# A change to a kernel

A Trainium2 kernel in raw Bass. Each change is traced through the code before it is run; then its result is given, and at the end why.

## The inputs

From the reference program:

~~~python
D_MODEL = 1024
BATCH = 1
SEQ = 256
DEPTH = 1
DEC_BATCH = 8
DEC_SEQ = 8
PAST_LEN = 2048
PAGE_SIZE = 128
SSD_INNER = 2 * D_MODEL
SSD_HEAD_DIM = 64
SSD_HEADS = SSD_INNER // SSD_HEAD_DIM
SSD_STATE = 128
SSD_GROUPS = 4
SSD_HPG = SSD_HEADS // SSD_GROUPS
CONV_K = 4
CONV_DIM = SSD_INNER + 2 * SSD_GROUPS * SSD_STATE
SSD_CHUNK = 128
GLA_HEADS = 4
GLA_KEY_DIM = D_MODEL // 2
GLA_VAL_DIM = D_MODEL
GLA_DK = GLA_KEY_DIM // GLA_HEADS
GLA_DV = GLA_VAL_DIM // GLA_HEADS
GLA_GATE_RANK = 16
GLA_TAU = 16.0
GLA_CHUNK = 64
N_EXPERTS = 16
N_EXPERT_GROUPS = 4
EXPERTS_PER_GROUP = N_EXPERTS // N_EXPERT_GROUPS
TOP_K = 2
EXPERT_FF = D_MODEL // 2
EPS = 1e-6
IN_SIZES = (SSD_INNER, CONV_DIM, SSD_HEADS, GLA_KEY_DIM, GLA_KEY_DIM, GLA_VAL_DIM, GLA_VAL_DIM,
            GLA_GATE_RANK, D_MODEL, D_MODEL)
IN_DIM = sum(IN_SIZES)
IN_OFFSETS = tuple(int(o) for o in np.cumsum(IN_SIZES)[:-1])
kernel_name = "hybrid_ssd_gla_moe_adaln_step"
~~~

The reference program's inputs, by name, type and shape:

~~~text
x_prompt: float32 [1, 256, 1024]
x_sample: float32 [8, 8, 1024]
c_prompt: float32 [1, 1024]
c_sample: float32 [8, 1024]
state_conv: float32 [1, 8, 3, 3072]
state_ssm: float32 [1, 8, 32, 64, 128]
state_gla: float32 [1, 8, 4, 128, 256]
w_ada: float32 [1, 1024, 6144]
b_ada: float32 [1, 6144]
norm1_w: float32 [1, 1024]
w_in: float32 [1, 1024, 10288]
conv_w: float32 [1, 4, 3072]
conv_b: float32 [1, 3072]
dt_bias: float32 [1, 32]
a_log: float32 [1, 32]
d_skip: float32 [1, 32]
ssd_norm_w: float32 [1, 2048]
w_ssd_br: float32 [1, 2048, 1024]
gla_gate_up: float32 [1, 16, 512]
gla_gate_b: float32 [1, 512]
gla_norm_w: float32 [1, 256]
w_gla_br: float32 [1, 1024, 1024]
merge_b: float32 [1, 2048]
w_out: float32 [1, 1024, 1024]
norm2_w: float32 [1, 1024]
w_router: float32 [1024, 16]
router_bias: float32 [16]
w_exp_gate: float32 [1, 16, 1024, 512]
w_exp_up: float32 [1, 16, 1024, 512]
w_exp_down: float32 [1, 16, 512, 1024]
final_norm_w: float32 [1024]
~~~

## The kernel

This version passes the check below. Parts that the changes do not touch are left out, as marked.

~~~python
from contextlib import ExitStack
import numpy as np
import concourse.bass as bass
from concourse import mybir
ALU = mybir.AluOpType
ACT = mybir.ActivationFunctionType
AX = mybir.AxisListType
F32 = mybir.dt.float32
U8 = mybir.dt.uint8
P = 128
D = 1024
KT = D // P
NP_, NS, ST = 256, 8, 8
NSAMP = NS * ST
T = NP_ + NSAMP
NSEQ = 1 + NS
QUAD = 32
# ... lines 18 to 32 left out
TAU = 16.0
# ... lines 34 to 47 left out
C_QS = C_EPS + 1
C_ID = C_QS + NSEQ
# ... lines 50 to 65 left out
def weight_order():
# ... lines 67 to 71 left out
    for i, c in enumerate(p2):
# ... lines 73 to 91 left out
N_CHUNK = len(ORDER)
F_SLOT = [5, 9, 14, 18]
N2 = 32
ROUTER_OS = 26
ROUTER_LOGITS = 2
# ... lines 97 to 104 stand in the diff
WIDE = BLOCKS * P
LEAD = R - 2
def build(nc, d):
    ctx = ExitStack()
    with ctx:
        def sb(name, shape, dt=F32):
            return ctx.enter_context(nc.sbuf_tensor(name, shape, dt))
# ... lines 112 to 118 left out
        hFw = sb("hF", [P, KT * T + 2 * ST])
        hF = hFw[:, 0:KT * T].rearrange("p (k t) -> p k t", t=T)
# ... lines 121 to 133 left out
        mod = sb("mod", [P, 48, NSEQ])
        modA = sb("modA", [P, KT, NSEQ])
        cF = sb("cF", [P, KT, NSEQ])
        scF = sb("scF", [P, KT, QUAD])
        rst = sb("rst", [P, T])
        cvs = sb("cvs", [P, NCONV, NS * 3])
# ... lines 140 to 146 left out
        G_SIZE = 9900
        G = sb("G", [P, G_SIZE])
# ... lines 149 to 153 left out
            def take(self, *dims, part=P):
                n = int(np.prod(dims))
                a = self.region[0:part, self.at:self.at + n]
                self.at += n
                assert self.at <= self.width, (self.at, self.width)
                if len(dims) == 2:
                    a = a.rearrange("p (a b) -> p a b", a=dims[0])
                if len(dims) == 3:
                    a = a.rearrange("p (a b c) -> p a b c", a=dims[0], b=dims[1])
                return a
# ... lines 164 to 183 left out
        tmpx.at = 14 * T
# ... lines 185 to 187 left out
        sn = ssd.take(2, NS, P)
        so = ssd.take(2, NS, P)
# ... lines 190 to 202 left out
        EB = prc.take(NS, HEADS)
        dtm = prc.take(NS, HEADS)
# ... lines 205 to 207 left out
        moe = Carve(G, G_SIZE)
        gbF = moe.take(KT, T)
        rs4 = moe.take(GROUPS, T)
        late = Carve(G, 6656)
        xT = late.take(3, D)
        gT = late.take(2, D)
        wT = late.take(D)
        gsx = late.take(KT, NSAMP)
        moe.at = late.width
        ssq = moe.take(3)
        spare = moe.take(1)
        combF = moe.take(3 * P)
        cpsS = moe.take(NSEQ)
# ... lines 221 to 228 stand in the diff
        pair = moe.take(3 * EG, 6)
        gsc = moe.take(3, EG)
        geq = moe.take(3, EG)
        gone = moe.take(3, EG)
        mx = moe.take(3, 1)
        mx2 = moe.take(3, 1)
        mb = moe.take(3, E)
        eq = moe.take(3, E)
        o12 = moe.take(6, E)
        o1, o2 = o12[:, 0:3], o12[:, 3:6]
        os_ = moe.take(4, E)
        pos = moe.take(3, 3 * E)
        comb = pos[:, 2]
        picks = moe.take(3, 3 * E)
        sel = moe.take(TOP, 9)
        cnt = moe.take(E)
        cin = moe.take(E)
        mf = moe.take(E + 1)
        meta = sb("meta", [P, E + 1], mybir.dt.int32)
        idx = sb("idx", [P, TOP, 6], mybir.dt.uint32)
        wr = sb("wr", [P, KT, QUAD])
        rb = sb("rb", [P, E])
        combB = xsF
        hT = regA[:, 2560:5632].rearrange("p (a c) -> p a c", a=3)
# ... lines 253 to 257 left out
        hF_ = hF[:, :, :].rearrange("p k t -> p (k t)")
        yE = hF_[:, 0:2 * 2 * WIDE].rearrange("p (v c) -> p v c", v=2)
        actT = hF_[:, 4 * WIDE:5 * WIDE].rearrange("p (k c) -> p k c", k=BLOCKS)
        xs01 = hF_[:, 0:2 * D].rearrange("p (a c) -> p a c", a=2)
# ... lines 262 to 275 left out
        pj = [ps("pjA"), ps("pjB")]
# ... lines 277 to 279 left out
        ident = cst[:, C_ID:C_ID + P]
        upper = cst[:, C_U:C_U + P]
        after = cst[:, C_R:C_R + P]
# ... lines 283 to 295 left out
        quads = cst[:, C_QS:C_QS + NSEQ]
        quads_e = cst[:, C_QE:C_QE + E]
        TT = [(0, P, P), (P, 2 * P, P), (NP_, T, NSAMP)]
# ... lines 299 to 315 left out
        s_rst = sem("s_rst")
# ... lines 317 to 321 left out
        s_mod = sem("s_mod")
# ... lines 323 to 400 left out
        s_rqc = sem("s_rqc")
        s_rtp = sem("s_rtp")
        s_rta = sem("s_rta")
# ... lines 404 to 415 left out
        s_ht = sem("s_ht")
        s_htc = sem("s_htc")
# ... lines 418 to 502 left out
        def _(sp):
# ... lines 504 to 622 left out
            with sp.If(few(sp)):
# ... lines 624 to 626 left out
                sp.dma_start(hT, d["xd"][2 * P:XROWS, :].rearrange("(a p) c -> p a c", p=P)).then_inc(s_xe[1], 16)
# ... lines 628 to 653 left out
            for t, (c0, c1, rows) in enumerate(TT):
                sp.wait_ge(s_f, t + 1)
                sp.dma_start(d["y"][c0:c1, :], hT[0:rows, t, :]).then_inc(s_out, 16)
# ... lines 657 to 663 left out
        def _(pe):
# ... lines 665 to 676 left out
            def ada(i, out):
                w = chunk(i)
                for k in range(KT):
                    q = k % 4 * QUAD
                    mm = pe.matmul(out[q:q + QUAD, 0:256], scF[:, k, :], w[:, k, :], start=(k < 4), stop=(k >= 4),
                                   tile_position=(0, q), skip_group_check=True)
# ... lines 683 to 685 left out
            def ada_turn(c, out):
                pe.wait_ge(s_adc, c + 1)
                for half in range(2):
                    mm = pe.matmul(out[:, half * NSEQ:(half + 1) * NSEQ],
                                      (adaS[:, c % 2, :] if c >= 8 else ada0[:, c % 4, :])[:, half * P:half * P + P],
                                   quads, start=True, stop=True)
# ... lines 692 to 711 left out
            for k in range(KT):
                q = k % 4 * QUAD
                mm = pe.matmul(b[1][q:q + QUAD, 0:T], wgl[:, k, :], hF[:, k, :], start=(k < 4), stop=(k >= 4),
                               tile_position=(0, q), skip_group_check=True)
# ... lines 716 to 736 left out
            def level(j):
# ... lines 738 to 747 left out
                left, right = (kF[:, hd, :], qF[:, hd, :]) if lv == 0 else (buf, buf)
                if size == 256:
                    pe.matmul(bank[:, 0:P], left[:, 0:P], right[:, P:2 * P], start=True, stop=True).then_inc(s_gp, 1)
# ... lines 751 to 763 left out
            def gla_read(hd):
# ... lines 765 to 767 left out
                for c in range(4):
                    mm = pe.matmul(b[4][QUAD * c:QUAD * c + QUAD, :], qg[:, 2 * ST * c:2 * ST * c + QUAD],
                                   sgi[:, 2 * c:2 * c + 2, :].rearrange("p a c -> p (a c)"), start=True, stop=True,
                                   tile_position=(0, QUAD * c))
# ... lines 772 to 793 left out
            def gla_state(hd, r):
# ... lines 795 to 798 left out
                for i in range(2):
                    rows = slice(QUAD * i, QUAD * i + QUAD)
                    mm = pe.matmul(b[2 + i], kds[rows, :], vm[rows, r, :], start=True, stop=True,
                                   tile_position=(QUAD * i, 0))
# ... lines 803 to 839 left out
            def b_turn(t):
# ... lines 841 to 845 left out
                for g in range(GROUPS):
# ... lines 847 to 849 left out
                    for c0, win in windows(bcFw, g):
                        mm = pe.matmul(b[0][c0:c0 + QUAD, g * P:g * P + P], win, ident, start=True, stop=True,
                                       tile_position=(0, c0))
                mm.then_inc(s_btr, 1)
            def cb(g):
# ... lines 855 to 859 left out
                for c0, win in windows(bcFw, g):
                    pe.matmul(b[3][c0:c0 + QUAD, NP_:T], win, bcF[:, 4 + g, NP_:T], start=True, stop=True,
                              tile_position=(0, c0))
# ... lines 863 to 866 left out
            for s in range(N2):
# ... lines 868 to 873 left out
                if s % 2:
                    pe.wait_ge(s_mod, 1 + s // 2)
# ... lines 876 to 912 left out
            def x_turn(q):
# ... lines 914 to 921 left out
                for c0, win in windows(xsFw, q):
                    mm = pe.matmul(b[0][c0:c0 + QUAD, 2 * P:3 * P], win, ident, start=True, stop=True,
                                   tile_position=(0, c0))
# ... lines 925 to 941 left out
            for q in range(PAIRS):
# ... lines 943 to 964 left out
                for j in range(2):
                    pe.matmul(b[4][:, NP_:T], yS[:, q % 2, j, :], pick[:, j, :], start=False, stop=True,
                              skip_group_check=True)
# ... lines 968 to 971 left out
                else:
                    pe.wait_ge(s_cbc, 3)
                    pe.wait_ge(s_mod, 17)
                for c in range(4):
                    rows = slice(QUAD * c, QUAD * c + QUAD)
                    mm = pe.matmul(upd[c][:, 0:2 * P], bT[rows, 2, g * P:g * P + P],
                                   xd[rows, 3:5, :].rearrange("p a c -> p (a c)"), start=True, stop=True,
                                   tile_position=(QUAD * c, 0))
# ... lines 980 to 1008 left out
            pe.wait_ge(s_mod, 17)
            for k in range(KT):
                q = k % 4 * QUAD
                mm = pe.matmul(b[0][q:q + QUAD, 0:NSEQ], wr[:, k, :], mod[:, 24 + k, :], start=(k < 4), stop=(k >= 4),
                               tile_position=(0, q), skip_group_check=True)
# ... lines 1014 to 1024 left out
            def square_sum(t):
                pe.wait_ge(s_sq, t + 1)
                mm = pe.matmul(b[0][:, 0:T], ones, rs4[:, 2 + t % 2, :], start=(t == 0), stop=(t == KT - 1),
                               skip_group_check=True)
                mm.then_inc(s_nss, 1)
            def router(ks):
                for k in ks:
                    pe.wait_ge(s_hk, 2 * k + 2)
                    q = k % 4 * QUAD
# ... lines 1034 to 1061 stand in the diff
                for half in range(2):
                    t = 2 * c + half
                    if c:
                        pe.wait_ge(s_mxv, 24 + 3 * (t - 2) + 2)
                    tile(w, half, gbF, 0, True, True)
# ... lines 1067 to 1074 left out
            router((4, 5, 6))
            square_sum(7)
            router((7,)).then_inc(s_rtq, 1)
            turn_u(0)
            pe.wait_ge(s_nsd, 2)
# ... lines 1080 to 1103 stand in the diff
            pe.matmul(ranks, upper, flat_os, start=True, stop=True)
            for t in range(1, 4):
                mm = pe.matmul(ranks[:, t * E:], ones, flat_os[:, 0:(4 - t) * E], start=False, stop=True,
                               skip_group_check=True)
            mm.then_inc(s_rank, 1)
            pe.wait_ge(s_htc, 6)
            pe.wait_ge(s_gsx, 1)
            for n in range(12):
                if n >= 4:
                    pe.wait_ge(s_tmc, n - 3)
                bank = (b[4], b[5], pj[0], pj[1])[n % 4]
                for k in range(4):
                    f = 4 * (n % 2) + k
                    if n < 6:
                        c0, c1, rows = TT[n // 2]
                        mm = pe.transpose(bank[0:rows, k * P:k * P + P], x2[:, f, c0:c1], ident)
                    elif n < 10:
                        col = vec[:, V_FIN + f:V_FIN + f + 1] if n < 8 else mod[:, 40 + f, 0:1]
                        mm = pe.matmul(bank[:, k * P:k * P + P], col.to_broadcast([P, P]), ident, start=True, stop=True)
                    else:
                        mm = pe.transpose(bank[0:NSAMP, k * P:k * P + P], gsx[:, f, :], ident)
                mm.then_inc(s_tm, 1)
            def turn_tokens(t):
                pe.wait_ge(s_xe[0] if t == 0 else s_xe[1], 16 if t == 0 else 32)
                if t:
                    pe.wait_ge(s_htc, 6 + t)
                    pe.wait_ge(s_hev, t)
                src = xs01[:, t, :] if t < 2 else hT[:, t - 2, :]
                for k in range(KT):
                    mm = pe.transpose(b[k // 4][:, (k % 4) * P:(k % 4 + 1) * P], src[:, k * P:(k + 1) * P], ident)
                mm.then_inc(s_xt2, 1)
            def tiled(bank, rows, w, first, last):
                for c in range(BLOCKS):
                    pe.matmul(bank[CAP:P, c * P:(c + 1) * P], rows(c, True), w[:, WIDE:512],
                              start=first and c == 0, stop=last, tile_position=(0, CAP), skip_group_check=True)
# ... lines 1139 to 1168 left out
            with pe.If(few(pe)):
                pe.wait_ge(s_tmc, 12)
                turn_tokens(0)
                pe.wait_ge(s_htc, 7)
# ... lines 1173 to 1253 left out
        def seqs(a):
            return a[:, NP_:T].rearrange("p (s t) -> p s t", t=ST)
        @block.scalar
        def _(act):
# ... lines 1258 to 1263 left out
            act.activation(scF[:, :, 0:NSEQ], cF[:, :, :], ACT.Silu).then_inc(s_silc, 1)
            def root(n):
                act.wait_ge(s_nss, n)
                act.activation(rst[:, :], b[0][:, 0:T], ACT.Sqrt, bias=eps, scale=1.0 / D).then_inc(s_nsd, 1)
            def ada_copy(c, src):
# ... lines 1269 to 1272 left out
                act.activation(dst[:, c % depth, :], src[:, 0:256], ACT.Copy).then_inc(s_adc, 1)
# ... lines 1274 to 1278 left out
            act.wait_ge(s_rst, 2)
            for k in range(KT // 2):
                act.activation(hF[:, k, 0:NP_], oF[:, k, 0:NP_], ACT.Identity, bias=mod[:, k, 0:1],
                               scale=modA[:, k, 0:1]).then_inc(s_mp, 1)
# ... lines 1283 to 1289 left out
            act.activation(glr[:, :], b[1][:, 0:T], ACT.Copy).then_inc(s_glrc, 1)
            def evac(g):
                tile_done(act, g)
                src = pj[g % 2][:, 0:T]
                if g < 4:
                    act.activation(qF[:, g, :], src, ACT.Copy, scale=float(GDK) ** -0.5).then_inc(s_ev, 1)
                elif g < 8:
                    act.activation(kF[:, g - 4, :], src, ACT.Copy).then_inc(s_ev, 1)
                elif g < 16:
                    if g >= 10:
                        act.wait_ge(s_vtr, g - 9)
                    act.activation(vst[:, g % 2, :], src, ACT.Copy).then_inc(s_ev, 1)
                elif g < 24:
                    act.activation(rF[:, g - 16, :], src, ACT.Copy).then_inc(s_ev, 1)
                elif g < 48:
# ... lines 1305 to 1310 left out
                    act.activation(row[:, S0:EXTW].rearrange("p (s t) -> p s t", t=SW)[:, :, 3:SW], seqs(src),
                                   ACT.Copy).then_inc(s_ev, 1)
                elif g < 64:
# ... lines 1314 to 1318 left out
                    act.activation(zF[:, g - 48, :], src, ACT.Copy).then_inc(s_ev, 1)
                elif g < 72:
                    if g == 64:
                        act.wait_ge(s_og, 1)
                    act.activation(rF[:, g - 64, :], src, ACT.Copy).then_inc(s_ev, 1)
# ... lines 1324 to 1331 left out
            act.activation(gax, gax, ACT.Exp, scale=-1.0).then_inc(s_gxa, 1)
# ... lines 1333 to 1338 left out
            for s in range(N2):
                for j in (2 * s, 2 * s + 1):
                    if j < NL * GH and j % NL:
                        hd, lv, size, n = level_of(j)
                        act.wait_ge(s_ge, 8 * hd + lv)
                        act.activation(ebuf[:, j % 2, 0:n], ebuf[:, j % 2, 0:n], ACT.Exp,
                                       scale=1.0 / TAU).then_inc(s_gexp, 1)
                if s in F_SLOT:
                    hd = F_SLOT.index(s)
                    act.wait_ge(s_kde, hd + 1)
                    act.activation(ekd, ekd, ACT.Exp, scale=1.0 / TAU).then_inc(s_kdx, 1)
# ... lines 1350 to 1352 left out
                    act.activation(eg, gF[:, hd, NP_:T], ACT.Exp, scale=1.0 / TAU).then_inc(s_kdx, 1)
                evac(16 + s)
                if s - 1 in F_SLOT:
# ... lines 1356 to 1359 left out
                    act.activation(oS, b[4][:, :].rearrange("p (a c) -> p a c", a=2), ACT.Copy).then_inc(s_ys, 1)
                if s % 2:
                    ada_copy(8 + s // 2, b[5])
                for hd in range(GH):
                    if s == F_SLOT[hd] + 2:
                        act.wait_ge(s_o, hd + 1)
                        for v in range(2):
                            act.activation(oF[:, 2 * hd + v, :], b[2 + v][:, 0:T], ACT.Copy).then_inc(s_oc, 1)
# ... lines 1368 to 1370 left out
                        act.activation(gfin, b[4][:, 0:GDV], ACT.Copy).then_inc(s_gpfc, 1)
# ... lines 1372 to 1376 left out
                if s == 21:
# ... lines 1378 to 1380 left out
                    act.activation(dta, dta, ACT.Exp, scale=-1.0).then_inc(s_dta, 1)
                    act.wait_ge(s_dta, 3)
                    act.activation(dta, dta, ACT.Ln, bias=1.0).then_inc(s_dta, 1)
                if s == 23:
# ... lines 1385 to 1391 left out
                    act.activation(csF[0:HEADS, :], b[2][0:HEADS, 0:T], ACT.Copy).then_inc(s_csa, 1)
# ... lines 1393 to 1399 left out
                if 25 <= s < 28:
                    t = s - 25
                    act.wait_ge(s_btr, t + 1)
                    act.activation(bT[:, t, :], b[0][:, :], ACT.Copy).then_inc(s_btc, 1)
# ... lines 1404 to 1420 left out
            for q in range(PAIRS):
# ... lines 1422 to 1429 left out
                for j in range(2):
                    cols = slice(64 * j, 64 * j + 64)
                    act.activation(yS[:, q % 2, :, cols], b[1][:, 0:2 * P].rearrange("p (a c) -> p a c", a=2)[:, :, cols],
                                   ACT.Copy, scale=ecs[:, 2 * q + j:2 * q + j + 1]).then_inc(s_ys, 1)
# ... lines 1434 to 1436 left out
                act.activation(fin2[:, q % 2, :], b[0][:, 3 * P:4 * P], ACT.Copy).then_inc(s_pfc, 1)
# ... lines 1438 to 1453 left out
                    act.wait_ge(s_ysm, t + 1)
                    act.activation(zF[:, 4 * t:4 * t + 4, :], xsF[:, 4 * t:4 * t + 4, :], ACT.Square).then_inc(s_ysq, 1)
            act.wait_ge(s_ynv, 4)
            act.activation(rs4, rs4, ACT.Sqrt).then_inc(s_ysd, 1)
# ... lines 1458 to 1463 stand in the diff
                if t >= 2:
                    act.wait_ge(s_nss, t)
                act.activation(rs4[:, 2 + t % 2, :], x2[:, t, :], ACT.Square).then_inc(s_sq, 1)
            act.wait_ge(s_nss, 1 + KT)
            act.activation(rst[:, :], b[0][:, 0:T], ACT.Sqrt, bias=eps, scale=1.0 / D).then_inc(s_nsd, 1)
# ... lines 1469 to 1483 stand in the diff
                rows = TT[t][2] if n < 6 else NSAMP if n >= 10 else P
                dst = xT[:, t] if n < 6 else wT if n < 8 else gT[:, t - 4]
                act.activation(dst[0:rows, half * 512:half * 512 + 512], (b[4], b[5], pj[0], pj[1])[n % 4][0:rows, :],
                               ACT.Copy).then_inc(s_tmc, 1)
            with act.If(few(act)):
                def copy_tokens(t):
                    act.wait_ge(s_xt2, t + 1)
                    act.activation(heS[:, 0:4, t * P:(t + 1) * P], b[0][:, :].rearrange("p (k c) -> p k c", k=4),
                                   ACT.Copy).then_inc(s_htc, 1)
                def rows_of(e, v, back):
                    at = act.value_load(meta[0:1, e + 1:e + 2] if isinstance(e, int) else meta[0:1, bass.ds(e + 1, 1)],
# ... lines 1495 to 1497 left out
                    act.activation(heF[:, v], rows_at(at), ACT.Copy).then_inc(s_hea, 1)
                copy_tokens(0)
                def one(e, v):
                    if isinstance(e, int) and e == 0:
# ... lines 1502 to 1504 left out
                        act.wait_ge(s_htc, 8)
# ... lines 1506 to 1509 left out
                        act.wait_ge(s_htc, 6 + XROWS // P)
# ... lines 1511 to 1518 left out
                def y_half(e, v, back):
# ... lines 1520 to 1522 left out
                    act.activation(yE[:, v].rearrange("p (b c) -> p b c", b=BLOCKS)[:, :, 0:P],
                                   pj[0][:, 0:WIDE].rearrange("p (b c) -> p b c", b=BLOCKS), ACT.Copy).then_inc(s_eya, 1)
                experts(act, one)
                y_half(E - 1, (E - 1) % 2, 0)
                for t, (c0, c1, rows) in enumerate(TT):
                    act.wait_ge(s_y12[t], 32)
                    act.activation(hT[0:rows, t, :], hT[0:rows, t, :], ACT.Copy,
                                   scale=sel[0:rows, 0, 6 + t:7 + t]).then_inc(s_w1, 1)
            with act.Else():
                act.wait_ge(s_xd, 16 * 6)
                act.wait_ge(s_ctr, 1)
                act.activation(combF[0:E, 0:T], b[2][0:E, 0:T], ACT.Copy).then_inc(s_ctc, 1)
                for e in range(E):
                    act.wait_ge(s_cbb, e + 1)
                    act.activation(combB[:, e, :], b[4 + e % 2][:, 0:T], ACT.Copy).then_inc(s_cbx, 1)
# ... lines 1538 to 1544 left out
                for n in range(6):
# ... lines 1546 to 1548 left out
                    act.activation(hT[0:rows, t, half * 512:half * 512 + 512], b[n % 2][0:rows, :],
                                   ACT.Copy).then_inc(s_ytc, 1)
            for t, (c0, c1, rows) in enumerate(TT):
# ... lines 1552 to 1555 left out
                act.activation(ssq[0:rows, t:t + 1], ssq[0:rows, t:t + 1], ACT.Sqrt, bias=eps[0:rows, :],
                               scale=1.0 / D).then_inc(s_fsd, 1)
        @block.gpsimd
        def _(pool):
            def modulate(n, src, shift):
# ... lines 1561 to 1563 left out
                pool.wait_ge(s_rst, n + 1)
# ... lines 1565 to 1578 left out
            for s in range(N2 + 1):
# ... lines 1580 to 1592 left out
                if s in F_SLOT:
# ... lines 1594 to 1600 left out
                    pool.tensor_tensor(qg[:, 0:NSAMP], qF[:, hd, NP_:T], eg, ALU.mult).then_inc(s_kdm, 1)
# ... lines 1602 to 1616 left out
                if s == 22:
                    pool.wait_ge(s_dtv, 4)
                    pool.tensor_tensor(dtm, dta[:, 2:3, :].to_broadcast([P, NS, HEADS]),
                                       seqs_m.unsqueeze(2).to_broadcast([P, NS, HEADS]), ALU.mult).then_inc(s_dtm, 1)
            for q in range(PAIRS):
                if q == 0:
# ... lines 1623 to 1631 left out
                    pool.tensor_tensor(wm, wdec[:, 3:4, :].to_broadcast([P, 2, HEADS]),
                                       half_m.unsqueeze(2).to_broadcast([P, 2, HEADS]), ALU.mult).then_inc(s_dtm, 1)
# ... lines 1634 to 1636 left out
                hs = slice(2 * q, 2 * q + 2)
# ... lines 1638 to 1642 left out
                pool.tensor_tensor(byhead(o_[:, 0:2]), byhead(x_[:, 0:2]),
                                   wdec[:, 0:2, hs].unsqueeze(3).to_broadcast([P, 2, 2, HD]), ALU.mult).then_inc(s_xdd, 1)
                pool.tensor_tensor(byhead(o_[:, 2:3]), byhead(x_[:, 0:1]),
                                   wdec[:, 2:3, hs].unsqueeze(3).to_broadcast([P, 1, 2, HD]), ALU.mult).then_inc(s_xdd, 1)
                pool.tensor_tensor(byhead(o_[:, 3:5]), byhead(x_[:, 2:3]).to_broadcast([P, 2, 2, HD]),
                                   wm[:, :, hs].unsqueeze(3).to_broadcast([P, 2, 2, HD]), ALU.mult).then_inc(s_xdd, 1)
# ... lines 1649 to 1651 left out
                pool.tensor_tensor(byhead(so[:, q % 2]), byhead(sn[:, q % 2]),
                                   EB[:, :, hs].unsqueeze(3).to_broadcast([P, NS, 2, HD]), ALU.mult).then_inc(s_sm, 1)
                if q == 1:
                    pool.wait_ge(s_onv, 13)
                    pool.wait_ge(s_sil, 1)
# ... lines 1657 to 1663 stand in the diff
                                            in_=hT[0:rows, t, :], in_offset=None).then_inc(s_xd, 16)
            with pool.If(few(pool)):
                pool.wait_ge(s_dsp, DISPATCH_STEPS)
                for v in range(2):
                    pool.wait_ge(s_yd[v], 32 * (E // 2))
                pool.wait_ge(s_xd, 16 * 6)
                for t, (c0, c1, rows) in enumerate(TT):
                    for j, dst in enumerate((hT, y2)):
# ... lines 1672 to 1682 left out
            for t, (c0, c1, rows) in enumerate(TT):
                pool.wait_ge(s_gm, t + 1)
                pool.tensor_tensor(hT[0:rows, t, :], hT[0:rows, t, :], xT[0:rows, t, :], ALU.add).then_inc(s_x3, 1)
        def masked_cb(dve, g):
            dve.wait_ge(s_cb, g + 1)
            o_ = cbm[:, g % 2, :]
            dve.tensor_tensor(o_[:, 0:NP_].rearrange("p (a c) -> p a c", a=2), b[3][:, 0:NP_].rearrange("p (a c) -> p a c", a=2),
                              upper.unsqueeze(1).to_broadcast([P, 2, P]), ALU.mult).then_inc(s_cbc, 1)
# ... lines 1691 to 1693 left out
        def _(dve):
            nv = Chain(dve, s_nv)
            st = Chain(dve, s_set)
            dve.memset(qg[:, NSAMP:], 0.0)
# ... lines 1698 to 1704 left out
            def norm(n, done):
                dve.wait_ge(s_nsd, n)
                dve.reciprocal(rst[:, :], rst[:, :]).then_inc(s_rst, 1)
                dve.wait_ge(s_rst, done)
# ... lines 1709 to 1719 left out
            dve.tensor_tensor(oF[:, :, :], oF[:, :, :], rst[:, :].unsqueeze(1).to_broadcast([P, KT, T]),
                              ALU.mult).then_inc(s_rst, 1)
            dve.wait_ge(s_ld0, 16)
            dve.wait_ge(s_adt, 8)
            dve.tensor_tensor(mod[:, 0:16, :], b[5][:, 0:16 * NSEQ].rearrange("p (a b) -> p a b", b=NSEQ),
                              vec[:, 0:16].unsqueeze(2).to_broadcast([P, 16, NSEQ]), ALU.add).then_inc(s_mod, 1)
            dve.wait_ge(s_mod, 1)
            scales(8, V_N1)
            dve.wait_ge(s_rst, 2)
# ... lines 1729 to 1742 left out
            for v in range(8):
# ... lines 1744 to 1746 left out
                dve.tensor_copy(vT[0:NSAMP, 2, v * P:v * P + P], b[4][0:NSAMP, 2 * P:3 * P]).then_inc(s_vcp, 1)
# ... lines 1748 to 1818 left out
            for s in range(N2 + 1):
# ... lines 1820 to 1838 left out
                for hd in range(GH):
                    if s == F_SLOT[hd] + 1:
# ... lines 1841 to 1845 left out
                        dve.tensor_copy(kds[0:NSAMP, :], b[4][0:NSAMP, 2 * P:3 * P]).then_inc(s_kdc, 1)
# ... lines 1847 to 1852 left out
                if s == 21:
                    dve.wait_ge(s_dtp, 1)
                    dve.tensor_tensor(dtx[:, 0:2, :], b[0][:, 0:64].rearrange("p (a b) -> p a b", a=2),
                                      dtb[:, :].unsqueeze(1).to_broadcast([P, 2, HEADS]), ALU.add).then_inc(s_dtv, 1)
# ... lines 1857 to 1890 left out
                if s and s % 2 == 0:
                    c = 7 + s // 2
                    dve.wait_ge(s_adt, c + 1)
                    dve.tensor_tensor(mod[:, 2 * c:2 * c + 2, :], b[5][:, 256:256 + 2 * NSEQ].rearrange("p (a b) -> p a b", b=NSEQ),
                                      vec[:, 2 * c:2 * c + 2].unsqueeze(2).to_broadcast([P, 2, NSEQ]),
                                      ALU.add).then_inc(s_mod, 1)
            def scaled(q):
# ... lines 1898 to 1902 left out
                dve.tensor_tensor(xdt[:, q % 2].rearrange("p a (h c) -> p a h c", h=2),
                                  b[0][:, 0:3 * P].rearrange("p (a h c) -> p a h c", a=3, h=2),
                                  dtx[:, :, hs].unsqueeze(3).to_broadcast([P, 3, 2, HD]), ALU.mult).then_inc(s_xdt, 1)
# ... lines 1906 to 1950 left out
            for g in range(GROUPS):
                dve.wait_ge(s_sil, 2 + g)
                y_ = xsF[:, 4 * g:4 * g + 4, :]
                dve.tensor_tensor(y_, y_, zF[:, 4 * g:4 * g + 4, :], ALU.mult).then_inc(s_ysm, 1)
# ... lines 1955 to 1969 left out
            for t in range(8):
# ... lines 1971 to 1980 left out
                if t in (5, 6, 7):
                    if t == 5:
                        yn.wait()
                    for u in ((0, 1, 2, 3, 4, 5), (6, 7, 8, 9, 10), (11, 12, 13, 14, 15))[t - 5]:
                        y_ = xsF[:, u, :]
# ... lines 1986 to 1994 left out
            dve.wait_ge(s_mod, 17)
            scales(32, V_N2)
            dve.tensor_copy(gsx.rearrange("p k (s t) -> p k s t", t=ST),
                            mod[:, 40:48, 1:].unsqueeze(3).to_broadcast([P, KT, NS, ST])).then_inc(s_gsx, 1)
            dve.memset(os_, 0.0)
            dve.memset(xsFw[:, NX * T:NX * T + CAP], 0.0)
            dve.memset(r3, 1.0)
            dve.memset(combF[:, T:], 0.0)
            dve.memset(cpsx[:, NSAMP:], 0.0)
            dve.wait_ge(s_rtq, 1)
            dve.tensor_copy(cpsS, b[0][:, 0:NSEQ])
            st(dve.tensor_copy(cpsx[:, 0:NSAMP].rearrange("p (s t) -> p s t", t=ST),
                               b[0][:, 1:NSEQ].unsqueeze(2).to_broadcast([P, NS, ST])))
            def residual(src, base, t, chain, tmp):
                x_ = x2[:, t, :]
                chain(dve.scalar_tensor_tensor(x_[:, 0:NP_], src[:, 0:NP_], mod[:, base + t, 0:1], x_[:, 0:NP_],
                                               ALU.mult, ALU.add))
                chain(dve.tensor_tensor(seqs(tmp), seqs(src), mod[:, base + t, 1:].unsqueeze(2).to_broadcast([P, NS, ST]),
                                        ALU.mult))
                chain.wait()
                chain(dve.tensor_tensor(seqs(x_), seqs(x_), seqs(tmp), ALU.add))
            for t in range(8):
                dve.wait_ge(s_used if t % 2 else s_first, C_OUT + t // 2 + 1)
                residual(pj[t % 2], 16, t, mv, rs4[:, t % 2, :])
                dve.tensor_scalar(hF[:, t, 0:NP_], x2[:, t, 0:NP_], modA[:, t, 0:1], None, ALU.mult).then_inc(s_hk, 1)
                mv.wait()
                dve.tensor_tensor(seqs(hF[:, t, :]), seqs(x2[:, t, :]), modA[:, t, 1:].unsqueeze(2).to_broadcast([P, NS, ST]),
                                  ALU.mult).then_inc(s_hk, 1)
                if t == 5:
                    dve.wait_ge(s_rtp, 1)
                    dve.tensor_copy(cT[:, 0:2, :], b[2][:, 0:E].unsqueeze(1).to_broadcast([P, 2, E]))
                    st(dve.tensor_copy(cT[:, 2, :], b[2][:, E:2 * E]))
# ... lines 2027 to 2035 stand in the diff
            rt = Chain(dve, s_rtv)
            def step(ins):
                rt(ins)
                rt.wait()
            def first_largest(out, val, w, prio, tmp):
                step(dve.tensor_reduce(mx, val, AX.X, ALU.max))
                step(dve.tensor_tensor(tmp, val, mx.to_broadcast([P, 3, w]), ALU.is_equal))
                step(dve.tensor_tensor(tmp, tmp, prio.unsqueeze(1).to_broadcast([P, 3, w]), ALU.mult))
                step(dve.tensor_reduce(mx2, tmp, AX.X, ALU.max))
# ... lines 2045 to 2051 stand in the diff
            step(dve.tensor_tensor(lg, lg, cT, ALU.add))
            assert rt.n == ROUTER_LOGITS, rt.n
            bie = flat(bi).rearrange("p (a b) -> p a b", a=3)
            dve.wait_ge(s_rta, 1)
            st.wait()
            step(dve.tensor_tensor(bie, scr, rb[:, :].unsqueeze(1).to_broadcast([P, 3, E]), ALU.add))
# ... lines 2058 to 2060 left out
            step(dve.tensor_reduce(flat(gsc).unsqueeze(2), pair, AX.X, ALU.max))
# ... lines 2062 to 2064 left out
            step(dve.tensor_tensor(mb4, bi, flat(gone).unsqueeze(2).to_broadcast([P, 12, EPG]), ALU.add))
# ... lines 2066 to 2069 left out
            step(dve.tensor_tensor(os_[0:NSAMP, 2], o1[0:NSAMP, 2], o2[0:NSAMP, 2], ALU.add))
# ... lines 2071 to 2084 left out
            dstep(dve.scalar_tensor_tensor(mf[:, 0:E], cin, -1.0, cnt, ALU.add, ALU.subtract))
            dstep(dve.tensor_tensor(pos[:, 0].rearrange("p (a b) -> p a b", a=3), ranks,
                                    mf[:, 0:E].unsqueeze(1).to_broadcast([P, 3, E]), ALU.add))
            o12_ = flat(o12).rearrange("p (j r) -> p j r", j=2)
            dstep(dve.tensor_tensor(picks[:, 0:2], o12_, pos[:, 0:1].to_broadcast([P, 2, 3 * E]), ALU.mult))
# ... lines 2090 to 2095 stand in the diff
            dstep(dve.tensor_reduce(mf[:, E:E + 1], cnt, AX.X, ALU.max))
            dstep(dve.tensor_copy(meta[:, :], mf))
            assert ds_.n == DISPATCH_META, ds_.n
            for j, o_ in enumerate((o1, o2)):
                dstep(dve.tensor_tensor(picks[:, 1:3], pos[:, 1:3], flat(o_).unsqueeze(1).to_broadcast([P, 2, 3 * E]), ALU.mult))
                dstep(dve.tensor_reduce(sel[:, j, 3:9].unsqueeze(2),
# ... lines 2102 to 2105 left out
            def gated(t, rows):
                if cm.n:
                    cm.wait()
                y_ = hT[0:rows, t, :]
                dve.tensor_tensor(y_, y_, gT[0:rows, t // 2, :], ALU.mult).then_inc(s_gm, 1)
            with dve.If(few(dve)):
# ... lines 2112 to 2116 left out
                def y_half(e, v, back):
# ... lines 2118 to 2120 left out
                    dve.tensor_copy(yE[:, v].rearrange("p (b c) -> p b c", b=BLOCKS)[:, :, P:2 * P],
                                    pj[1][:, 0:WIDE].rearrange("p (b c) -> p b c", b=BLOCKS)).then_inc(s_eyv, 1)
# ... lines 2123 to 2141 left out
                turned(E - 1, 0)
                y_half(E - 1, (E - 1) % 2, 0)
                for t, (c0, c1, rows) in enumerate(TT):
                    dve.wait_ge(s_w1, t + 1)
                    cm(dve.scalar_tensor_tensor(hT[0:rows, t, :], y2[0:rows, t, :], sel[0:rows, 1, 6 + t:7 + t],
# ... lines 2147 to 2155 stand in the diff
                for k in range(KT):
                    hm(dve.tensor_scalar(hF[:, k, 0:NP_], hF[:, k, 0:NP_], mod[:, 24 + k, 0:1], None, ALU.add))
                h_ = hF[:, :, NP_:T].rearrange("p k (s t) -> p k s t", t=ST)
                hm(dve.tensor_tensor(h_, h_, mod[:, 24:32, 1:].unsqueeze(3).to_broadcast([P, KT, NS, ST]), ALU.add))
                dve.wait_ge(s_tm, 12)
# ... lines 2161 to 2170 left out
                def add_down(e, back):
                    for c in range(2):
                        for t in range(4):
                            down_done(dve, e, c, t, back)
                            row = yacc[:, 2 * t + c, :]
                            if isinstance(e, int) and e == back:
                                dve.tensor_copy(row, pj[t % 2][:, 0:T]).then_inc(s_ya, 1)
                            else:
                                if c == 0 and t == 0:
                                    dve.wait_ge(s_ya, 8 * e - 8 * back)
                                dve.tensor_tensor(row, row, pj[t % 2][:, 0:T], ALU.add).then_inc(s_ya, 1)
# ... lines 2182 to 2184 left out
                for t, (c0, c1, rows) in enumerate(TT):
                    dve.wait_ge(s_ytc, 2 * t + 2)
                    gated(t, rows)
            for t, (c0, c1, rows) in enumerate(TT):
# ... lines 2189 to 2191 left out
                y_ = hT[0:rows, t, :]
                dve.scalar_tensor_tensor(y_, y_, ssq[0:rows, t:t + 1], wT[0:rows, :], ALU.mult, ALU.mult).then_inc(s_f, 1)
def constants():
# ... lines 2195 to 2209 left out
    own = once[:, None] & (tok[:, None] // ST == tok[None, :] // ST)
# ... lines 2211 to 2290 left out
    for k, shape in outs.items():
# ... lines 2292 to 2305 left out
~~~

## The check

Each version is built for the chip and then run in the instruction-level simulator with its race detector on. The run must end, and the outputs must be finite and agree with the reference within bounds. A version can fail by a data race, a semaphore race, a deadlock, NaN or inf, wrong values, a read of memory that it has not written, or a refusal by the build. The simulator fills memory that was never written with NaN and refuses most reads of bytes that still belong to an earlier tile.

## Change 1, to the kernel above

~~~diff
--- before.py
+++ after.py
@@ -97,8 +97,7 @@
 DISPATCH_IDX = 7
 DISPATCH_META = 11
 DISPATCH_STEPS = 16
-SHIFT_QUAD = [0, 1, 2, 3, 1, 2]
-TURNS = [(0, 0), (1, 0), (2, 0), (0, 1), (1, 1), (2, 1)]
+TURNS = [(0, 0), (0, 1), (1, 0), (1, 1), (2, 0), (2, 1)]
 assert N_CHUNK - C_MOE == 6 * E and R == 6 and XROWS % P == 0
 AHEAD = 3
 BLOCKS = CAP // QUAD
@@ -221,8 +220,7 @@
         cpsx = moe.take(P)
         cT = moe.take(3, E)
         lg = moe.take(3, E)
-        shR = moe.take(D)
-        s9 = moe.take(NSAMP)
+        shX = moe.take(KT, NSAMP)
         r3 = moe.take(3)
         scr = moe.take(3, E)
         bi = moe.take(3 * EG, EPG)
@@ -1034,28 +1032,21 @@
                     mm = pe.matmul(b[1][q:q + QUAD, 0:T], wr[:, k, :], hF[:, k, :], start=(k < 4), stop=(k >= 4),
                                    tile_position=(0, q), skip_group_check=True)
                 return mm
-            turn_bank = [b[3], pj[0], pj[1], b[4], b[5], b[0]]
+            turn_bank = [b[3], b[0], pj[0], pj[1], b[4], b[5]]
             def turn_u(n):
                 t, half = TURNS[n]
                 c0, c1, rows = TT[t]
                 for k in range(4):
-                    pe.matmul(turn_bank[n][0:rows, k * P:k * P + P], hF[:, 4 * half + k, c0:c1], ident,
-                              start=(k == 0), stop=False, skip_group_check=True)
+                    mm = pe.transpose(turn_bank[n][0:rows, k * P:k * P + P], hF[:, 4 * half + k, c0:c1], ident)
+                mm.then_inc(s_ht, 1)
             def shift_rows():
-                flat_mod = mod[:, :, :].rearrange("p a q -> p (a q)")
                 for k in range(KT):
-                    at = (24 + k) * NSEQ
-                    for q in range(4):
-                        mm = pe.matmul(b[4 + k // 4][QUAD * q:QUAD * q + QUAD, k % 4 * P:k % 4 * P + P],
-                                       flat_mod[:, at:at + QUAD], ident, start=True, stop=True, tile_position=(0, QUAD * q))
+                    mm = pe.matmul(pj[k // 4][0:NSAMP, k % 4 * P:k % 4 * P + P], shX[:, k, :], ident, start=True, stop=True)
                 mm.then_inc(s_ht, 1)
-            def turn_shift(n):
-                t, half = TURNS[n]
-                c0, c1, rows = TT[t]
-                q = SHIFT_QUAD[n] * QUAD
-                left = s9[q:q + NSEQ, :] if t == 2 else rst[q:q + 1, c0:c1]
-                pe.matmul(turn_bank[n][0:rows, :], left, shR[q:q + left.shape[0], 512 * half:512 * half + 512],
-                          start=False, stop=True, tile_position=(q, 0), skip_group_check=True).then_inc(s_ht, 1)
+                for k in range(KT):
+                    mm = pe.matmul(b[4 + k // 4][:, k % 4 * P:k % 4 * P + P], mod[:, 24 + k, 0:1].to_broadcast([P, P]), ident,
+                                   start=True, stop=True)
+                mm.then_inc(s_ht, 1)
             pe.wait_ge(s_mxv, 24)
             for c in range(4):
                 w = chunk(C_OUT + c)
@@ -1080,24 +1071,17 @@
             for t, (c0, c1, rows) in enumerate(TT):
                 mm = pe.matmul(b[0][0:rows, t:t + 1], rst[:, c0:c1], ident[:, 0:1], start=True, stop=True)
             mm.then_inc(s_rtp, 1)
-            pe.wait_ge(s_rqc, 1)
+            pe.wait_ge(s_rqc, 2)
             pe.wait_ge(s_set, 9 + 1)
             for t in range(3):
                 mm = pe.matmul(b[2][:, t * E:(t + 1) * E], combF[:, t * P:(t + 1) * P], quads_e, start=True, stop=True)
             mm.then_inc(s_rtp, 1)
             shift_rows()
+            pe.wait_ge(s_rst, 4)
             turn_u(1)
-            turn_u(2)
-            pe.wait_ge(s_rta, 3)
-            turn_u(3)
-            turn_u(4)
-            pe.wait_ge(s_rst, 3)
-            for n in range(4):
-                turn_shift(n)
-            pe.wait_ge(s_rst, 5)
-            turn_u(5)
-            turn_shift(4)
-            turn_shift(5)
+            for n, copied in ((2, 2), (3, 3), (4, 5), (5, 7)):
+                pe.wait_ge(s_rta, copied)
+                turn_u(n)
             pe.wait_ge(s_rtv, ROUTER_OS)
             ranks = b[1][:, 64:64 + 4 * E]
             flat_os = os_.rearrange("p a b -> p (a b)")
@@ -1458,6 +1442,9 @@
             for t in range(8):
                 act.activation(rF[:, t, :], rF[:, t, :], ACT.Sigmoid,
                                bias=vec[:, V_MRG + t:V_MRG + 1 + t]).then_inc(s_sil, 1)
+            act.wait_ge(s_mod, 17)
+            act.activation(shX.rearrange("p k (s t) -> p k s t", t=ST),
+                           mod[:, 24:32, 1:].unsqueeze(3).to_broadcast([P, KT, NS, ST]), ACT.Copy).then_inc(s_rqc, 1)
             act.activation(spare, eps, ACT.Sqrt)
             for t in range(KT):
                 act.wait_ge(s_mxv, 24 + 3 * t + 3)
@@ -1469,15 +1456,11 @@
             act.activation(spare, eps, ACT.Sigmoid)
             act.wait_ge(s_rtv, ROUTER_LOGITS)
             act.activation(scr, lg, ACT.Sigmoid).then_inc(s_rta, 1)
-            act.wait_ge(s_ht, 1)
-            for half in range(2):
-                act.activation(shR[:, 512 * half:512 * half + 512], b[4 + half][:, :], ACT.Copy).then_inc(s_rta, 1)
-            act.wait_ge(s_rst, 5)
-            for n, (t, half) in enumerate(TURNS):
+            for t, half in ((2, 0), (2, 1), (0, 0), (1, 0), (0, 1), (1, 1)):
                 rows = TT[t][2]
-                act.wait_ge(s_ht, n + 2)
-                act.activation(hT[0:rows, t, half * 512:half * 512 + 512], (b[3], pj[0], pj[1], b[4], b[5], b[0])[n][0:rows, :],
-                               ACT.Copy, scale=r3[0:rows, t:t + 1]).then_inc(s_htc, 1)
+                act.wait_ge(s_ht, 2 if t < 2 else 1)
+                act.activation(hT[0:rows, t, half * 512:half * 512 + 512], (pj if t == 2 else b[4:6])[half][0:rows, :],
+                               ACT.Copy).then_inc(s_rta, 1)
             for n in range(12):
                 t, half = divmod(n, 2)
                 act.wait_ge(s_tm, n + 1)
@@ -1657,7 +1640,7 @@
                     pool.tensor_tensor(oF[:, :, :], oF[:, :, :], rF[:, :, :], ALU.mult).then_inc(s_og, 1)
             pool.wait_ge(s_dsp, DISPATCH_IDX)
             for t, (c0, c1, rows) in enumerate(TT):
-                pool.wait_ge(s_htc, 4 + t)
+                pool.wait_ge(s_htc, 2 * t + 2)
                 for j in range(TOP):
                     pool.indirect_dma_start(out=d["xd"][:, :],
                                             out_offset=bass.IndirectOffsetOnAxis(ap=idx[0:rows, j, t:t + 1], axis=0),
@@ -2027,9 +2010,6 @@
             dve.wait_ge(s_rtq, 2)
             dve.tensor_copy(combF[:, 0:T], b[1][:, 0:T]).then_inc(s_rqc, 1)
             dve.wait_ge(s_nsd, 2)
-            own = slice(2 * QUAD, 2 * QUAD + NSEQ)
-            dve.tensor_tensor(s9[own, :].rearrange("p (s t) -> p s t", t=ST), seqs(rst[own, :]),
-                              quads[own, 1:].unsqueeze(2).to_broadcast([NSEQ, NS, ST]), ALU.mult).then_inc(s_rst, 1)
             dve.wait_ge(s_rtp, 2)
             dve.reciprocal(r3[:, 0:2], b[0][:, 0:2]).then_inc(s_rst, 1)
             dve.reciprocal(r3[0:NSAMP, 2:3], b[0][0:NSAMP, 2:3]).then_inc(s_rst, 1)
@@ -2045,7 +2025,7 @@
                 step(dve.tensor_tensor(out, tmp, mx2.to_broadcast([P, 3, w]), ALU.is_equal))
             def flat(a):
                 return a.rearrange("p a b -> p (a b)")
-            dve.wait_ge(s_rst, 5)
+            dve.wait_ge(s_rst, 4)
             dve.wait_ge(s_rtp, 3)
             step(dve.tensor_tensor(lg, b[2][:, 0:3 * E].rearrange("p (a b) -> p a b", a=3),
                                    r3.unsqueeze(2).to_broadcast([P, 3, E]), ALU.mult))
@@ -2090,6 +2070,13 @@
             dstep(dve.tensor_reduce(sel[:, :, 0:3], picks[:, 0:2].rearrange("p a (b c) -> p a b c", b=3), AX.X, ALU.add))
             dstep(dve.tensor_copy(idx[:, :, 0:3], sel[:, :, 0:3]))
             assert ds_.n == DISPATCH_IDX, ds_.n
+            dve.wait_ge(s_rta, 7)
+            for n, (t, half) in enumerate(TURNS):
+                rows = TT[t][2]
+                dve.wait_ge(s_ht, 3 + n)
+                y_ = hT[0:rows, t, half * 512:half * 512 + 512]
+                dve.scalar_tensor_tensor(y_, (b[3], b[0], pj[0], pj[1], b[4], b[5])[n][0:rows, :], r3[0:rows, t:t + 1], y_,
+                                         ALU.mult, ALU.add).then_inc(s_htc, 1)
             dstep(dve.tensor_tensor(pos[:, 1].rearrange("p (a b) -> p a b", a=3), ranks,
                                     yrow.unsqueeze(1).to_broadcast([P, 3, E]), ALU.add))
             dstep(dve.tensor_scalar(mf[:, 0:E], mf[:, 0:E], 1.0, None, ALU.add))
@@ -2147,9 +2134,9 @@
                                                 hT[0:rows, t, :], ALU.mult, ALU.add))
                     gated(t, rows)
             with dve.Else():
-                dve.wait_ge(s_ht, 7)
+                dve.wait_ge(s_ht, 8)
                 dve.reciprocal(rst[:, :], rst[:, :]).then_inc(s_rst, 1)
-                dve.wait_ge(s_rst, 6)
+                dve.wait_ge(s_rst, 5)
                 hm = Chain(dve, s_hk, 2 * KT)
                 hm(dve.tensor_tensor(hF[:, :, :], hF[:, :, :], rst[:, :].unsqueeze(1).to_broadcast([P, KT, T]), ALU.mult))
                 hm.wait()
~~~

### Trace

1. Hunks in order.
- TURNS becomes t-major and SHIFT_QUAD is dropped.
- shR (1024) and s9 (64) become shX (8×64 = 512).
- turn_bank becomes b3, b0, pj0, pj1, b4, b5. turn_u now transposes and increments s_ht, shift_rows writes pj and b4/b5 and increments s_ht twice, and turn_shift is removed.
- PE waits s_rqc 2, calls shift_rows, waits s_rst 4, calls turn_u(1), then calls turn_u(2..5) behind s_rta 2, 3, 5, 7.
- ACT writes shX (s_rqc). It later makes six copies from PSUM to hT, waiting on s_ht and incrementing s_rta.
- Pool waits s_htc 2t+2.
- DVE loses the s9 op, so s_rst counts fall by one. It adds six scalar_tensor_tensor ops that increment s_htc. Its Else branch waits s_ht 8 and s_rst 5.

2. Space: the carve shrinks by 1088 − 512 = 576 elements per partition, so the assert in `take` cannot newly fire.

3. shX is written by ACT behind `act.wait_ge(s_mod, 17)`, the same count that PE uses before it reads `mod[:, 24 + k, :]`. The source is `mod[:, 24:32, 1:]`, shape [P,8,8], broadcast to [P,8,8,8], and the output view is [P,8,8,8]. The shapes agree. PE reads shX after `pe.wait_ge(s_rqc, 2)`. The printed increments are ACT's one and DVE's one (the combF copy), so 2 needs both. Whether a left-out line waits on s_rqc is not shown, nor is the earlier owner of the bytes in G; neither is guessed at.

4. s_rst: norm and earlier work bring it to 2, as the old waits show (s9 made 3, the two r3 reciprocals 4 and 5). Now the reciprocals make 3 and 4. `dve.wait_ge(s_rst, 4)` and `pe.wait_ge(s_rst, 4)` both mean that r3 is complete. Else: one more increment gives 5, and `dve.wait_ge(s_rst, 5)` matches. turn_u(1) overwrites b0, whose columns 0:3 feed r3; the wait for 4 covers that read, and the cpsS and cpsx reads of b0 are earlier DVE work.

5. Do PE's writes of pj in shift_rows hit the residual's reads? DVE's residual loop reads `pj[t % 2]` before its combF copy raises s_rqc. The ops are in order on DVE, whose queue is strict FIFO, and PE waits for that count. The residual chains have been waited on by later s_hk work, so pj is free of readers. This one is closed by `pe.wait_ge(s_rqc, 2)`.

6. s_ht counted by hand. The unchanged lines above the matmuls that read rst still say `router((7,)).then_inc(s_rtq, 1)`, then `turn_u(0)`, then `pe.wait_ge(s_nsd, 2)`. turn_u now ends in `mm.then_inc(s_ht, 1)`.
- turn_u(0), b3: s_ht = 1
- shift_rows, pj half: 2
- shift_rows, b4/b5 half: 3
- turn_u(1), b0: 4
- turn_u(2), pj0: 5
- turn_u(3), pj1: 6
- turn_u(4), b4: 7
- turn_u(5), b5: 8

7. DVE against that table: `dve.wait_ge(s_ht, 3 + n)` gives 3 for n=0 (b3, done since 1), 4 for n=1 (b0), 6 for n=3 (pj1) and 8 for n=5 (b5). All are right. The Else wait of 8 is also the full total.

8. ACT against it: `act.wait_ge(s_ht, 2 if t < 2 else 1)`. The first copy is (2, 0), which reads pj[0][0:64] and waits for s_ht ≥ 1. The table says that 1 is turn_u(0), a transpose into b3, and the pj half is 2. The next, (2,1), reads pj[1] on the same count. The third, (0,0), reads b4 at s_ht ≥ 2, which promises only the pj half; (1,0), (0,1) and (1,1) read b4, b5, b5 likewise. Every count is one short.

9. Does another wait on ACT supply the order? Before the copies, ACT has `act.wait_ge(s_rtv, ROUTER_LOGITS)`, value 2. DVE reaches that after `dve.wait_ge(s_rst, 4)` and `dve.wait_ge(s_rtp, 3)`. s_rtp is raised to 3 by the quads_e matmuls into b2, which PE issues before `shift_rows()`. Nothing that DVE waits on there comes from shift_rows. ACT's own Sigmoid op adds nothing from PE. So no chain leads from the matmuls into pj or b4/b5 to ACT's reads.

10. Could timing hide it? Two DVE steps and a Sigmoid run between s_rtp 3 and the first copy, while PE streams sixteen 128-column matmuls. On some schedules PE may be done, but that is no ordering. The PSUM page of the Trainium skill says that TensorE writing and ScalarE reading one bank and quadrant at once raises a collision, and that semaphores should guard by bank. Here pj0, pj1, b4 and b5 are read on ACT with no guard against the writes that produce the data.

11. Does the rest hang? s_rta: the Sigmoid is 1, the copies 2 to 7. turn_u(2) on pj0 waits for 2, the (2,0) copy. turn_u(3) on pj1 waits for 3, turn_u(4) on b4 for 5 (both b4 copies), turn_u(5) on b5 for 7. DVE's router steps do not wait on s_ht, and its new loop follows ROUTER_OS and DISPATCH_IDX. `dve.wait_ge(s_rta, 7)` is met, because ACT needs only s_ht 2. There is no cycle.

12. s_htc: TURNS is t-major, so after 2t+2 increments both halves of t are done, and Pool's wait agrees. The total of 6 satisfies `pe.wait_ge(s_htc, 6)` before b4, b5 and pj are reused.

13. Operands: scalar_tensor_tensor has one PSUM tensor, an SBUF scalar r3 and the SBUF hT slice, which is one PSUM input as the PSUM page allows. The fp32 transpose outputs are 128 columns each, four to a 2 KiB bank. For arithmetic, h·r3 + shift equals the old (h + shift·rst)·r3, since r3 is the reciprocal of rst. The t=2 shift from shX gives 64 rows. Values would be sound if ordered.

14. Is it instead a semaphore race? All s_ht increments come from PE in issue order, and matmuls complete in program order by the TensorE page, so each count has a definite meaning. The waits are simply too low; the fault is in the data.

15. Forecast: the build should go through, with no hang. The first fault met is ACT's copy of pj[0] at s_ht ≥ 1, unordered with shift_rows writing pj[0]; the same holds for b4 and b5 at 2. Wrong or stale values rank below it, as they depend on the schedule. A data race is expected.

Verdict before the run: it fails with a data race (chance of passing: 4 in 100).

### Result

The version failed with a data race.

~~~text
PsumBankConflict: PSUM bank conflict (core 0): Activation READ(pjA) and the earlier PE WRITE(pjA) both use PSUM bank 0, partitions 0-31, and nothing orders them: the earlier instruction is PE instruction #1919 and engine Activation is only synchronized with PE instructions through #1915.
Prior Instruction I-3388 :  PE Matmult out=[dt.float32@pjA_set+384:[[512, 64], [1, 128]]] in=[dt.float32@cst_set+138:[[1356, 128], [1, 128]], dt.float32@G_set+7469:[[9900, 128], [1, 64]]] start_tensor_calc=True stop_tensor_calc=True tile_size=(128, 64) tile_position=(0, 0) 
Current Instruction I-6210 : ACT Activation wait:S[s_ht]>=1 out=[dt.float32@regA_set+4608:[[5632, 64], [1, 512]]] in=[dt.float32@pjA_set:[[512, 64], [1, 512]], 0, 1, 0] func=ActivationFunctionType.Copy  update:S[s_rta]++1
~~~

## Trying a fix

Step 8 found this fault: `act.wait_ge(s_ht, 2 if t < 2 else 1)` is the message's Activation wait of 1, satisfied by PE #1915, `turn_u(0)`'s last transpose, while PE #1919 is `shift_rows` writing pjA from G. The b4 and b5 copies carry the same slip.

~~~diff
--- before.py
+++ after.py
@@ -1459,5 +1459,5 @@
             for t, half in ((2, 0), (2, 1), (0, 0), (1, 0), (0, 1), (1, 1)):
                 rows = TT[t][2]
-                act.wait_ge(s_ht, 2 if t < 2 else 1)
+                act.wait_ge(s_ht, 3 if t < 2 else 2)
                 act.activation(hT[0:rows, t, half * 512:half * 512 + 512], (pj if t == 2 else b[4:6])[half][0:rows, :],
                                ACT.Copy).then_inc(s_rta, 1)
~~~

Count 2 comes after `shift_rows` has written both pj banks, count 3 after b4 and b5, so all six copies are ordered. PE raises both before its first wait on `s_rta` for a copy, and count 3 needs no copy, so no cycle appears. DVE's `3 + n` and the Else wait of 8 already fit. What remains is a fault hidden behind the first: a left-out wait on a renumbered semaphore, or an earlier user of shX's bytes. A pass is likely. Chance of passing: 85 in 100.

The patched version passed the check.

The run confirms that the fault is gone and no other fails the check; the patched version was not run on a chip. The patch cures: each copy waits for the matmuls that fill its bank, and nothing of the change is lost. In the try, "PE #1915, `turn_u(0)`'s last transpose" is false: #1919 is the fourth `shift_rows` matmul, so #1915 is the `quads_e` matmul just before the first. No other printed place needs mending.

## Why change 1 failed

The deciding rule is that TensorE writing and ScalarE reading one bank and quadrant must be ordered. It stands on the PSUM page of the Trainium skill; the counts come from the code. Before the change `turn_u` raised nothing, so the first s_ht increment was that of `shift_rows` itself, and ACT's wait for 1 covered its writes. By that page a chip can raise `PSUM_COLLISION` and return wrong data, and reading before the write gives stale rows (not run).

The trace in hindsight. Steps 6, 8 and 9 decided it and hold: the first two give the table and the short waits, and step 9 shows that no other chain covers the reads. The result settles step 9's question for pjA; the same shortfall on pjB, b4 and b5 follows from the code, though the message does not reach it. The patched version keeps the s_rst, s_rta and s_htc counts of steps 4, 11 and 12, and its run bears them out. Step 3 left open other waits on s_rqc and the earlier owner of shX's bytes; the pass shows no fault there in the simulator.

To carry over. When a helper that an unchanged early call also uses gains a semaphore increment, count the increments in issue order from that first call, and check that each read is ordered after the writes it needs, by its own wait's count or by another chain.
